# A change to a kernel

A Trainium2 kernel in Tile. Each change is traced through the code before it is run; then its result is given, and at the end why.

## The inputs

From the reference program:

~~~python
D_MODEL = 1024
BATCH = 1
SEQ = 512
DEPTH = 2
CHUNK = 64
PLE_DIM = 256
NORM_EPS = 1e-6
N_EVEN = (DEPTH + 1) // 2
N_ODD = DEPTH // 2
A_HEADS = 8
A_HEAD_DIM = 64
A_KV_DIM = 64
A_WIDTH = A_HEADS * A_HEAD_DIM
IDX_HEADS = 4
IDX_DIM = 64
TOPK_MAX = 256
B_HEADS = 8
B_HEAD_DIM = 64
B_WIDTH = B_HEADS * B_HEAD_DIM
DECAY_LORA = 64
AAA_LORA = 64
GATE_LORA = 128
RWKV_GN_EPS = 64e-5
A_COLS = (A_WIDTH, A_KV_DIM, A_KV_DIM, IDX_HEADS * IDX_DIM, IDX_DIM, IDX_HEADS)
B_COLS = (B_WIDTH, B_WIDTH, B_WIDTH, DECAY_LORA, AAA_LORA, GATE_LORA)
A_TOTAL = sum(A_COLS)
B_TOTAL = sum(B_COLS)
MIX_WIDTH = A_WIDTH + B_WIDTH
C_INNER = 2 * D_MODEL
C_HEADS = 4
C_HEAD_DIM = C_INNER // C_HEADS
C_CONV = 4
C_QKV_BLOCK = 4
C_GN_EPS = 1e-5
FFN_HIDDEN = -(-(8 * D_MODEL) // (3 * 256)) * 256
kernel_name = "hybrid_dsa_rwkv7_mlstm_trunk"
~~~

The reference program's inputs, by name, type and shape:

~~~text
x: float32 [1, 512, 1024]
p: float32 [2, 1, 512, 256]
mix_norm: float32 [2, 1024]
a_q_gain: float32 [1, 64]
a_k_gain: float32 [1, 64]
w_in_e: float32 [1, 1024, 2756]
b_mu: float32 [1, 1792]
b_w0: float32 [1, 512]
b_w2: float32 [1, 64, 512]
b_a0: float32 [1, 512]
b_a2: float32 [1, 64, 512]
b_g2: float32 [1, 128, 512]
b_k_k: float32 [1, 512]
b_k_a: float32 [1, 512]
b_r_k: float32 [1, 8, 64]
b_gn_g: float32 [1, 512]
b_gn_b: float32 [1, 512]
w_out_e: float32 [1, 1024, 1024]
c_w_up: float32 [1, 1024, 4096]
c_conv_w: float32 [1, 4, 1, 2048]
c_conv_b: float32 [1, 2048]
c_wq: float32 [1, 512, 4, 4]
c_wk: float32 [1, 512, 4, 4]
c_wv: float32 [1, 512, 4, 4]
c_w_if: float32 [1, 6144, 8]
c_b_i: float32 [1, 4]
c_b_f: float32 [1, 4]
c_mh_g: float32 [1, 2048]
c_skip: float32 [1, 2048]
c_w_down: float32 [1, 2048, 1024]
ffn_norm: float32 [2, 1024]
ffn_w_gate: float32 [2, 1024, 2816]
ffn_w_up: float32 [2, 1024, 2816]
ffn_w_down: float32 [2, 2816, 1024]
ple_w: float32 [2, 256, 1024]
ple_norm: float32 [2, 1024]
ple_w_gate: float32 [2, 1024, 1024]
~~~

## The kernel

This version passes the check below. Parts that the changes do not touch are left out, as marked.

~~~python
from collections import deque
from contextlib import ExitStack, contextmanager
import numpy as np
import concourse.bass as bass
import concourse.tile as tile
from concourse import mybir
F32 = mybir.dt.float32
F32R = mybir.dt.float32r
I32 = mybir.dt.int32
AF = mybir.ActivationFunctionType
OP = mybir.AluOpType
AX = mybir.AxisListType
PSUM = bass.MemoryType.PSUM
DRAM = bass.MemoryType.DRAM
P = 128
S = 512
# ... lines 17 to 22 left out
NT = S // P
# ... lines 24 to 28 left out
VECS = [("mix_norm0", 8), ("mix_norm1", 8), ("ffn_norm0", 8), ("ffn_norm1", 8),
        ("ple_norm0", 8), ("ple_norm1", 8), ("mu", 14), ("w0", 4), ("a0", 4), ("kk", 4), ("ka", 4),
        ("rk", 4), ("gng", 4), ("gnb", 4), ("qg", 1), ("kg", 1), ("cw", 64), ("cb", 16), ("mhg", 16), ("skip", 16)]
# ... lines 32 to 37 left out
def tl(c, n=P):
    return slice(c * n, (c + 1) * n)
class Trunk:
    def __init__(self, ctx, tc, a):
# ... lines 42 to 47 left out
        self.dram = pool("scratch", 1, space=DRAM)
        self.slots = deque()
        self.slot_of = {}
        self.kept = self.due = self.xhi = None
        self.xd = self.dram.tile([KD, P, S], F32, name="xd")
        self.ped = self.dram.tile([KD, P, S], F32, name="ped")
        self.more(pool("arena", 1), SLOTS)
        self.first_rows()
    def more(self, pool, n):
        self.slots.extend((pool, f"{pool.name}{i}") for i in range(n))
    def take(self, name="t", dt=F32):
        slot = self.slots.popleft()
        t = slot[0].tile([P, S], dt, name=name, tag=slot[1], bufs=1)
        self.slot_of[id(t)] = t, slot
        return t
    def takes(self, n, name="t", dt=F32):
        return [self.take(name, dt) for _ in range(n)]
    def pair(self, name):
        return self.takes(2, name, F32R)
    def give(self, *tiles):
        if self.kept is not None:
            self.kept.extend(tiles)
            return
        for t in tiles:
            self.slots.append(self.slot_of.pop(id(t))[1])
    def first_rows(self):
        self.vecs = self.cpool.tile([P, NV], F32, name="vecs")
        self.nc.sync.dma_start(self.vecs, self.a["vecs"])
    def constants(self):
        nc, cp = self.nc, self.cpool
        self.ones = cp.tile([P, P], F32, name="ones")
        nc.vector.memset(self.ones, 1.0)
        def tri(m, op):
            nc.gpsimd.affine_select(out=m, in_=self.ones, compare_op=op, fill=0.0, base=0,
# ... lines 82 to 100 stand in the diff
        self.heads = lambda j: hsel[:, j]
        nc.gpsimd.memset(hsel, 0.0)
        self.hblk = cp.tile([P, P], F32, name="hblk")
        nc.gpsimd.memset(self.hblk, 0.0)
        for b in range(2):
            for j in range(4):
                nc.gpsimd.memset(hsel[64 * b:64 * b + 64, j, 2 * j + b:2 * j + b + 1], 1.0)
            nc.gpsimd.memset(self.hblk[64 * b:64 * b + 64, 64 * b:64 * b + 64], 1.0)
        self.center = cp.tile([P, P], F32, name="center")
        nc.vector.scalar_tensor_tensor(self.center, self.hblk, -1.0 / 64, self.ident, op0=OP.mult, op1=OP.add)
        self.causal = cp.tile([P, 2 * P], F32, name="causal")
        nc.gpsimd.memset(self.causal[:, :P], 0.0)
        nc.gpsimd.affine_select(out=self.causal[:, P:], in_=self.ones, compare_op=OP.is_ge, fill=0.0, base=0,
                                pattern=[[1, P]], channel_multiplier=-1)
        own = cp.tile([P, 19], F32, name="own")
        self.ka1, self.mu1, self.qkg = own[:, 0:4], own[:, 4:18], own[:, 18:19]
        nc.vector.tensor_scalar(self.ka1, self.vec("ka", 0, 4), -1.0, 1.0, op0=OP.mult, op1=OP.add)
        nc.vector.tensor_scalar(self.mu1, self.vec("mu", 0, 14), -1.0, 1.0, op0=OP.mult, op1=OP.add)
        nc.vector.tensor_tensor(self.qkg, self.vec("qg"), self.vec("kg"), op=OP.mult)
    def vec(self, name, i=0, n=1):
        c = VCOL[name] + i
        return self.vecs[:, c:c + n]
    def aux(self, name="aux"):
        return self.paux.tile([P, S], F32, name=name, tag="aux", bufs=self.naux)
    def bank(self, name):
        return self.pmm.tile([P, S], F32, name=name, tag="mm", bufs=self.nmm)
    @contextmanager
    def later(self, by):
        p = self.tc.cur_priority
        self.tc.cur_priority = p + by
        yield
        self.tc.cur_priority = p
    def weights(self, src, n):
        nc = self.nc
        raw = self.wraw.tile([P, n], F32, name="wraw", tag="wraw")
        nc.sync.dma_start(raw, src)
        hi = self.wsp.tile([P, n], F32R, name="whi", tag="whi")
        lo = self.wsp.tile([P, n], F32R, name="wlo", tag="wlo")
        nc.scalar.copy(hi, raw)
        self.wlo_engine.tensor_tensor(lo, raw, hi.bitcast(F32), op=OP.subtract)
        return hi, lo
    def split(self, hi, lo, src):
        self.nc.scalar.copy(hi, src)
# ... lines 144 to 148 left out
    def stack(self, st, src, half):
        a, b = (slice(64 * i, 64 * i + 64) for i in (half, 1 - half))
        self.nc.scalar.copy(st[a], src[a])
# ... lines 152 to 155 left out
    def project(self, src, xhi, xlo, m=P, cols=None):
        nc = self.nc
        n = len(xhi)
        outs, runs = [], {}
        for run in cols or [slice(0, S)]:
# ... lines 161 to 173 left out
        if xhi is self.xhi and self.due:
# ... lines 175 to 177 left out
    def rsqrt(self, v, n, name):
# ... lines 179 to 186 left out
        for _ in range(3):
# ... lines 188 to 203 left out
    def sums(self, groups, sel, ps=None):
        nc = self.nc
        ps = self.aux("sums") if ps is None else ps
        for i in range(len(groups[0])):
            for g, tiles in enumerate(groups):
                self.quarter(ps, g, sel(i), tiles[i], i == 0, i == len(tiles) - 1)
        return self.turned(ps)
    def quarter(self, ps, g, left, right, start, stop):
        self.nc.tensor.matmul(ps[32 * g:32 * g + 32, :P], left, right, start=start, stop=stop,
                              tile_position=(0, 32 * g))
    def turned(self, ps):
        nc = self.nc
        rows = self.sm.tile([P, P], F32, name="rows", tag="rows")
        nc.scalar.copy(rows, ps[:, :P])
        nc.tensor.transpose(ps[:, P:2 * P], rows, self.ident)
        return ps[:, P:2 * P].rearrange("p (g n) -> p g n", n=32)
    def spread(self, v, copy=None):
# ... lines 221 to 223 left out
        (copy or nc.vector.tensor_copy)(e.rearrange("p (c n k) -> p c n k", c=NT, n=n),
                                        v.unsqueeze(3).to_broadcast([P, NT, n, P // n]))
        ps = self.aux("spread")
# ... lines 227 to 235 left out
    def norm_split(self, m, gain):
        nc = self.nc
        g = self.vec(gain, m)
        hi, lo = self.pair("x")
# ... lines 240 to 243 left out
    def norm_square(self, m):
        nc = self.nc
        if m == 0:
            nc.scalar.activation(self.acc, self.x[m], AF.Square)
        else:
            sq = self.take()
            nc.scalar.activation(sq, self.x[m], AF.Square)
            nc.gpsimd.tensor_tensor(self.acc, self.acc, sq, op=OP.add)
            self.give(sq)
# ... lines 253 to 256 left out
    def norm_rms(self, acc, ps=None):
        nc = self.nc
        ps = self.sums([[acc[:, tl(c)]] for c in range(NT)], lambda i: self.ones[:, :32], ps)
# ... lines 260 to 262 left out
        pb = self.spread(r.unsqueeze(2))
        self.rstd = self.take()
        nc.scalar.copy(self.rstd, pb)
# ... lines 266 to 268 left out
    def load_x(self, src=None):
        self.x = self.takes(KD)
        for m in range(KD):
            self.nc.sync.dma_start(self.x[m], (self.a["x"] if src is None else src)[m])
    def even(self):
        nc, a = self.nc, self.a
        with ExitStack() as ctx:
            self.rp = ctx.enter_context(self.tc.tile_pool(name="even", bufs=1))
            four = lambda name: self.rp.tile([P, 4, S], F32, name=name)
            self.Rt, self.bonus, self.gate = four("Rt"), four("bonus"), four("gate")
# ... lines 279 to 296 left out
    def first(self):
        nc, a = self.nc, self.a
        runs = [(a["w_ikw"], 68), (a["w_in"][14], P), (a["w_in"][15], P)]
        self.norm_begin()
        self.x = self.takes(KD)
        raws = {}
        def load_w(i, half):
            src, m = runs[i]
            raw = raws[i, half] = self.take()
            nc.sync.dma_start(raw[:, :4 * m], src[:, 4 * m * half:4 * m * half + 4 * m])
# ... lines 307 to 312 left out
        outs = [self.aux("mm") for _ in runs]
        for k in range(KD):
            self.norm_split(k, "mix_norm0")
            for i, (_, m) in enumerate(runs):
                half, c = divmod(k, 4)
                if c == 0:
                    raw = raws[i, half]
                    n = 4 * m
                    raws[i, half] = hi, lo = self.pair("w")
                    nc.scalar.copy(hi[:, :n], raw[:, :n])
                    nc.vector.tensor_tensor(lo[:, :n], raw[:, :n], hi[:, :n].bitcast(F32), op=OP.subtract)
                    self.give(raw)
                hi, lo = raws[i, half]
# ... lines 326 to 330 left out
        for hl in raws.values():
# ... lines 332 to 335 left out
        self.norm_rms(self.acc, self.ppo.tile([P, S], F32, name="ss", tag="po", bufs=1))
        self.give(*self.x)
        tiles = []
        for (_, m), ps in zip(runs, outs):
# ... lines 340 to 342 left out
    def taken(self, i, m=P, src=None):
        o = self.take()
        ps = self.project(self.a["w_in"][i] if src is None else src, self.xhi, self.xlo, m)
# ... lines 346 to 354 left out
    def in_proj(self, ikw, *iq):
        nc, a = self.nc, self.a
        lora = self.takes(2)
# ... lines 358 to 366 left out
        sg, av = self.takes(4), self.takes(4)
        sigmoids = []
        for j in range(4):
            ps = self.aux("decay")
            nc.tensor.matmul(ps, lora[0][:, tl(j)], wa, start=True, stop=True)
            sigmoids.append(nc.scalar.activation(sg[j], ps, AF.Sigmoid, bias=self.vec("w0", j)))
            ps = self.aux("a")
# ... lines 374 to 381 left out
        inv = self.takes(4)
# ... lines 383 to 385 left out
        with self.tc.issue_after(last.ins):
            for j in range(4):
                nc.scalar.activation(inv[j], sg[j], AF.Exp, scale=EXP_HALF)
                nc.scalar.activation(dec[j], sg[j], AF.Exp, scale=-EXP_HALF)
                nc.scalar.copy(self.PL[:, :, j], dec[j].rearrange("p (n t) -> p n t", t=64)[:, :, 63])
        self.give(self.reset)
        self.KK, self.Bt, self.Kt = [], [], []
        def key(j, ks):
            d3 = dec[j].rearrange("p (n t) -> p n t", t=64)
            sq = self.take()
            nc.scalar.activation(sq, ks, AF.Square, scale=self.vec("kk", j))
            ps = self.sums([[sq[:, tl(c)]] for c in range(NT)], self.heads)
            self.give(sq)
            v = self.sm.tile([P, 8], F32, name="kkv", tag="kkv")
            nc.vector.tensor_scalar(v.rearrange("p (c n) -> p c n", n=2), ps[:, :, :2], 1e-24, None, op0=OP.max)
            pb = self.spread(self.rsqrt_act(v, 8, "rk").rearrange("p (c n) -> p c n", c=NT), nc.scalar.copy)
            kk, bt, kt = self.takes(3)
            self.KK.append(kk)
            self.Bt.append(bt)
            self.Kt.append(kt)
            nc.gpsimd.tensor_tensor(bt, av[j], inv[j], op=OP.mult)
# ... lines 407 to 412 left out
            nc.gpsimd.tensor_tensor(kt, av[j], inv[j], op=OP.mult)
# ... lines 414 to 418 left out
        self.give(*inv)
# ... lines 420 to 433 left out
        for j in range(4):
            rs = self.shifted(j)
            nc.gpsimd.tensor_tensor(self.Rt[:, j], rs, dec[j], op=OP.mult)
            nc.vector.scalar_tensor_tensor(self.bonus[:, j], rs, self.vec("rk", j), av[j], op0=OP.mult, op1=OP.mult)
# ... lines 438 to 442 left out
        for j in range(4):
            gp = self.aux("gate")
            nc.tensor.matmul(gp, g2[:, tl(j)], xg, start=True, stop=True)
            bp = self.aux("bonus")
            bo, gate = self.bonus[:, j], self.gate[:, j]
            nc.tensor.matmul(bp, self.hblk, bo, start=True, stop=True)
            nc.vector.tensor_tensor(bo, bp, vs[j], op=OP.mult)
            nc.scalar.copy(gate, gp)
            nc.vector.scalar_tensor_tensor(bo, bo, self.vec("gnb", j), gate, op0=OP.add, op1=OP.mult)
            nc.scalar.mul(gate, gate, self.vec("gng", j))
        self.give(xg, g2)
        self.V = []
        for c in range(NT):
            ps = self.aux("vtok")
            for j in range(4):
                nc.tensor.matmul(ps[:, tl(j)], vs[j][:, tl(c)], self.center, start=True, stop=True)
            self.V.append(self.take())
            nc.scalar.copy(self.V[c], ps)
# ... lines 461 to 463 left out
    def scores(self):
        nc = self.nc
        iwt = self.rp.tile([P, NT, 4], F32, name="iwt")
        for c in range(1, NT):
            pt = self.aux("pt")
# ... lines 469 to 474 left out
        ik = self.pair("ik")
        for hp in (0, 64):
            nc.scalar.copy(ik[0][hp:hp + 64], self.ikw[0:64])
# ... lines 478 to 480 left out
        for c in range(1, NT):
# ... lines 482 to 484 left out
            for h in range(4):
                ps = self.aux("logit")
# ... lines 487 to 497 left out
    def choose(self, c, i):
# ... lines 499 to 504 left out
        else:
            nc.vector.tensor_scalar(acc, acc, -2.9e38, MASKED, op0=OP.is_gt, op1=OP.mult)
    def rms_heads(self, tiles, name):
        nc = self.nc
        n = 2 * len(tiles)
        sqs = self.takes(len(tiles))
        for sq, t in zip(sqs, tiles):
            nc.scalar.activation(sq, t, AF.Square)
        ps = self.sums([[sq[:, tl(c)] for sq in sqs] for c in range(NT)], self.heads)
# ... lines 514 to 518 left out
    def keys_in(self):
        nc = self.nc
        kv = self.taken(16)
        rk = self.rms_heads([kv], "rkk")
        yield
        k2, self.vt = self.takes(2)
        vt = self.vt
        nc.scalar.copy(k2[0:64], kv[0:64])
        nc.scalar.copy(k2[64:128], kv[0:64])
        pb = self.spread(rk[:, :, 0:1])
        nc.vector.scalar_tensor_tensor(k2, pb, self.qkg, k2, op0=OP.mult, op1=OP.mult)
        self.k2 = self.pair("k2")
        self.split(*self.k2, k2)
        self.give(k2)
        for c in range(NT):
            pt = self.aux("pt")
            nc.tensor.transpose(pt[:, :P], kv[:, tl(c)], self.ident)
            nc.scalar.copy(vt[:, 64 * c:64 * c + 64], pt[:, 64:128])
        self.give(kv)
    def attend(self):
# ... lines 539 to 542 left out
        yield
        self.ya = [self.pair("ya") for _ in range(4)]
        halves = [slice(0, 64), slice(64, 128)]
        po = {}
        def probs(n, c):
            return [self.big[n % 3][:, S * hp:S * hp + P * (c + 1)] for hp in range(2)]
        def score(n, c, j):
# ... lines 550 to 555 left out
            for hp, pr in enumerate(probs(n, c)):
                s = st[:, tl(hp)]
                self.stack(s, self.q[j][:, tl(c)], hp)
                if ps is None or c > 1:
# ... lines 560 to 567 left out
            for hp, pr in enumerate(probs(n, c)):
                nc.scalar.activation(pr, pr, AF.Exp, scale=rq[:, hp:hp + 1], bias=mx[:, hp:hp + 1],
                                     accum_out=rs[:, hp:hp + 1])
            nc.vector.reciprocal(rs, rs)
            for hp, pr in enumerate(probs(n, c)):
                nc.vector.tensor_scalar(pr, pr, rs[:, hp:hp + 1], None, op0=OP.mult)
        turned = {}
        def turn(n, c, j):
            w = P * (c + 1)
            turned[n] = []
            pt = None
            for hp, pr in enumerate(probs(n, c)):
                o = 256 * hp if c < 2 else 0
                if pt is None or c > 1:
                    pt, pT = self.bank("pt"), self.take()
                for s in range(c + 1):
                    nc.tensor.transpose(pt[:, o + P * s:o + P * s + P], pr[:, tl(s)], self.ident)
                nc.scalar.copy(pT[:, o:o + w], pt[:, o:o + w])
                turned[n].append((pT, o))
        def values(n, c, j):
            if j == 0:
                po[c] = self.ppo.tile([P, S], F32, name="po", tag="po", bufs=1)
            pts = turned.pop(n)
            for s in range(c + 1):
                for r, (pT, o) in zip(halves, pts):
                    nc.tensor.matmul(po[c][r, tl(j)], self.vt[:, 64 * s:64 * s + 64], pT[:, o + P * s:o + P * s + P],
                                     start=s == 0, stop=s == c)
            self.give(pts[0][0])
            if c > 1:
                self.give(pts[1][0])
            if j == 3:
                for i, (hi, lo) in enumerate(self.ya):
                    self.split(hi[:, tl(c)], lo[:, tl(c)], po[c][:, tl(i)])
        todo = [(n, *divmod(n, 4)) for n in range(16)]
        for n in range(16 + 3):
            for f, lag in ((score, 0), (turn, 2), (values, 3)):
                if 0 <= n - lag < 16:
# ... lines 605 to 619 stand in the diff
        nc = self.nc
# ... lines 621 to 628 stand in the diff
                nc.sync.dma_start(ab[p0:p0 + 8].rearrange("h (s t) -> s h t", t=32),
                                  r3[32 * b:32 * b + 32, :, 32 * (b % 2):32 * (b % 2) + 32])
        nc.sync.dma_start(self.big[1][:, :1024], ab)
    def solve(self):
        nc = self.nc
        two = lambda t: t[:, :1056].rearrange("p (e r) -> p e r", r=528)[:, :, :512].rearrange(
            "p e (s t) -> p e s t", t=32)[:, :, :, :16]
        x, u, w = two(self.big[0]), two(self.big[1]), self.big[2]
        nc.gpsimd.memset(self.big[0][:, :1056], 0.0)
        nc.gpsimd.memset(self.big[0][:, :1024:33], 1.0)
        for s in range(14, -1, -1):
            n = 15 - s
            w4 = w[:, :2 * n * n].rearrange("p (e c t) -> p e c t", e=2, t=n)
            nc.vector.tensor_tensor(w4, x[:, :, s + 1:, s + 1:],
                                    u[:, :, s, s + 1:].unsqueeze(2).to_broadcast([P, 2, n, n]), op=OP.mult)
            last = nc.vector.tensor_reduce(x[:, :, s + 1:, s], w4, axis=AX.X, op=OP.add, negate=True)
        tb = self.dram.tile([P, 32 * 32], F32, name="tb")
        nc.sync.dma_start(tb, self.big[0][:, :1024])
        self.invt = self.takes(2, "invt")
        for i, t in enumerate(self.invt):
            for b in range(4):
                p0 = 32 * b + 16 * i
                nc.sync.dma_start(t[32 * b:32 * b + 32].rearrange("t (m s) -> t m s", s=32),
                                  tb[p0:p0 + 16].rearrange("m (t s) -> t m s", s=32))
        self.invs, self.offs = [None, None], [None, None]
        self.inv, self.off = [None] * NT, [None] * NT
        return last
    def corner(self, two):
        nc = self.nc
        d, dt = self.take("d"), self.invt[two]
        raw = [self.raws[2 * two + i].rearrange("s (h t) -> s h t", t=64) for i in range(2)]
        nc.vector.transpose(d, dt)
        f = self.take()
        ps = self.aux("half")
        for n in range(16):
            for b in range(4):
                r, o = slice(32 * b, 32 * b + 16), 32 * (b % 2)
                nc.tensor.matmul(ps[32 * b:32 * b + 32, tl(n, 32)], raw[n // 8][r, n % 8, o:o + 32], dt[r, tl(n, 32)],
                                 start=True, stop=True, tile_position=(32 * b, 32 * b))
        nc.scalar.activation(f, ps, AF.Identity, scale=self.mlate)
        yield
        ps = self.aux("half")
        for n in range(16):
            for b in range(4):
                r = slice(32 * b, 32 * b + 32)
                nc.tensor.matmul(ps[r, tl(n, 32)], f[r, tl(n, 32)], d[r, tl(n, 32)], start=True, stop=True,
                                 tile_position=(32 * b, 32 * b))
        inv = self.take("inv")
        nc.vector.tensor_tensor(inv, d, ps, op=OP.subtract)
        nc.vector.transpose(dt, inv)
        yield
        ps = self.aux("corner")
        for n in range(16):
            for b in (0, 64):
                nc.tensor.matmul(ps[b + 32:b + 64, tl(n, 32)], raw[n // 8][b:b + 32, n % 8, 32:64],
                                 dt[b:b + 32, tl(n, 32)], start=True, stop=True, tile_position=(b, b + 32))
        nc.scalar.copy(f[32:64], ps[32:64])
        nc.vector.tensor_copy(f[96:128], ps[96:128])
        yield
        ps = self.aux("corner")
        for n in range(16):
            for b in (0, 64):
                nc.tensor.matmul(ps[b:b + 32, tl(n, 32)], f[b + 32:b + 64, tl(n, 32)], inv[b + 32:b + 64, tl(n, 32)],
                                 start=True, stop=True, tile_position=(b + 32, b))
        off = d
        nc.scalar.mul(off[0:32], ps[0:32], -1.0)
        nc.vector.tensor_scalar(off[64:96], ps[64:96], -1.0, None, op0=OP.mult)
        self.invs[two], self.offs[two] = inv, off
        for i in range(2):
            c = 2 * two + i
# ... lines 699 to 713 stand in the diff
            self.nc.tensor.transpose(ps[:, tl(j)], src[j][:, tl(c)], self.ident)
        return ps
    def rwkv(self):
        self.r = [{} for _ in range(NT)]
        self.state = None
        def chain(*gens):
            for g in gens:
                yield from g
        def front(c):
            return chain(self.r_in(c), *([self.corner(c // 2)] if c % 2 == 0 else []), self.r_apply(c),
                         self.r_read(c))
        def back(c):
            return chain(self.r_step(c), self.r_out(c))
        at = chain(self.attend(), self.mixes())
        em = self.embed(0)
        done = object()
        def merge(main, *rest):
            due = [0.0] * len(rest)
            while next(main, done) is not done:
                for i, (g, n) in enumerate(rest):
                    due[i] += n
                    while due[i] >= 1:
                        due[i] -= 1
                        next(g, None)
        next(em)
        merge(front(0), (at, 1.2), (em, 0.6))
        for c in range(1, NT):
            b = back(c - 1)
            merge(front(c), (b, 1), (at, 0.7 if c < 3 else 0.8), (em, 0.05))
            merge(b, (at, 1))
        merge(back(NT - 1), (at, 0.5), (em, 0.3))
        for _ in chain(at, em):
            pass
    def r_in(self, c):
        nc, r = self.nc, self.r[c]
        r["B"], r["K"] = Bk, Kk = self.takes(2)
# ... lines 750 to 759 stand in the diff
        yield
        for g in range(2):
            ps = self.aux("akv")
            for h in range(4 * g, 4 * g + 4):
                for k in (slice(0, 64), slice(64, 128)):
                    nc.tensor.matmul(ps[k, tl(h % 4, 64)], ak[k, tl(h, 64)], self.V[c][k, tl(h, 64)],
                                     start=True, stop=True)
            nc.scalar.copy(z4[g][:, :, 64:128], ps[:, :256].rearrange("p (h k) -> p h k", k=64))
            yield
        self.give(ak)
        nc.scalar.copy(Bk, self.tokens(self.Bt, c))
        yield
        nc.scalar.copy(Kk, self.tokens(self.Kt, c))
# ... lines 773 to 854 stand in the diff
                lambda h: X[h // 4][:, P * (h % 4) + 64:P * (h % 4) + 128])
# ... lines 856 to 882 stand in the diff
        nc.vector.tensor_scalar(v.rearrange("p (j n) -> p j n", n=2), ps[:, :, :2], 1.0 / 64, 64e-5, op0=OP.mult, op1=OP.add)
        rv = self.rsqrt_act(v, 8, "rv").rearrange("p (j n) -> p j n", n=2)
        yield
        yield
        pb = self.spread(rv)
        nc.vector.tensor_tensor(y, y, pb, op=OP.mult)
        b3 = self.bonus[:, :, tl(c)]
        (nc.gpsimd if c < NT - 1 else nc.vector).tensor_tensor(b3, y3, b3, op=OP.add)
# ... lines 891 to 897 stand in the diff
        nc, a = self.nc, self.a
        self.give(*self.k2, self.vt, *self.bias)
        self.load_x()
        for m in range(KD):
            ps = self.project(a["w_out"][m][:, :S], *zip(*self.ya))
            nc.vector.tensor_tensor(self.x[m], self.x[m], ps, op=OP.add)
            yield
    def out_proj(self, after):
        nc, a = self.nc, self.a
        self.norm_begin()
        for m in range(KD):
            ps = self.project(a["w_out"][m][:, S:], *zip(*self.yb))
            nc.vector.tensor_tensor(self.x[m], self.x[m], ps, op=OP.add)
            self.norm_tile(m, after)
        self.norm_end()
        for hl in self.ya + self.yb:
            self.give(*hl)
    def odd(self, after):
        self.up_proj()
        self.mlstm_gates()
        self.H = [{} for _ in range(4)]
        self.wlo_engine = self.nc.gpsimd
        steps = {"k": self.m_scores, "z": self.m_gate, "n": self.m_num, "t": self.m_tail, "d": self.m_down}
        for s in "k0 z0 n0 k1 t0 z1 n1 d0 k2 t1 z2 n2 d1 k3 t2 z3 n3 t3 d2".split():
            if s == "d0":
                self.load_x(self.xd)
            if s == "t3":
                em = self.embed(1)
                for _ in range(4):
                    next(em)
            steps[s[0]](int(s[1]))
        for _ in em:
            pass
# ... lines 931 to 934 left out
    def fold_maps(self):
        nc, a = self.nc, self.a
        raw, rec, prod = self.takes(3)
        nc.sync.dma_start(raw[:, :192], a["c_qkv"])
        wif = self.take()
        nc.sync.dma_start(wif[:, :384], a["c_w_if"])
        w4 = [raw[:, tl(w, 64)].rearrange("p (q i j) -> p q i j", i=4, j=4) for w in range(3)]
        r4 = rec[:, :384].rearrange("p (q i n) -> p q i n", i=4, n=24)
        gates = self.take()
        def total(out, n):
            nc.vector.tensor_reduce(out, prod[:, :4 * n].rearrange("p (n j) -> p n j", j=4), axis=AX.X, op=OP.add)
        for w in range(3):
            for q in range(4):
                g = wif[:, 128 * w + 32 * q:128 * w + 32 * q + 32].rearrange("p (j g) -> p g j", g=8)
                nc.vector.tensor_tensor(prod[:, tl(q)].rearrange("p (i g j) -> p i g j", i=4, j=4),
                                        w4[w][:, q].unsqueeze(2).to_broadcast([P, 4, 8, 4]),
                                        g.unsqueeze(1).to_broadcast([P, 4, 8, 4]), op=OP.mult)
# ... lines 952 to 955 left out
        for q in range(4):
            nc.vector.tensor_tensor(prod[:, tl(q, 64)].rearrange("p (i l j) -> p i l j", i=4, j=4),
                                    w4[0][:, q].unsqueeze(2).to_broadcast([P, 4, 4, 4]),
                                    w4[1][:, q].unsqueeze(1).to_broadcast([P, 4, 4, 4]), op=OP.mult)
        total(gates[:, :64], 64)
        nc.vector.tensor_copy(r4[:, :, :, 16:20], gates[:, :64].rearrange("p (q i l) -> p q i l", i=4, l=4))
        nc.vector.tensor_copy(r4[:, :, :, 20:24], w4[2])
        rows = self.dram.tile([16 * P, 24], F32, name="maps")
        nc.sync.dma_start(rows.rearrange("(p r) n -> p (r n)", r=16), rec[:, :384])
        self.give(raw, wif, rec, prod, gates)
# ... lines 966 to 972 left out
        nc.gpsimd.affine_select(out=self.mblk, in_=self.ones[:, :32], compare_op=OP.is_ge, fill=0.0, base=0,
                                pattern=[[-4, 32]], channel_multiplier=1)
        nc.gpsimd.affine_select(out=self.mblk, in_=self.mblk, compare_op=OP.is_ge, fill=0.0, base=3,
                                pattern=[[4, 32]], channel_multiplier=-1)
    def block_diagonal(self, out, rows):
        self.nc.gpsimd.tensor_tensor(
            out.rearrange("p (t b l) -> p t b l", b=32, l=4), rows.unsqueeze(2).to_broadcast([P, 4, 32, 4]),
            self.mblk.unsqueeze(1).unsqueeze(3).to_broadcast([P, 4, 32, 4]), op=OP.mult)
    def up_proj(self):
        nc, a = self.nc, self.a
        self.xm, self.xc = self.takes(16), self.takes(16)
        self.gps = self.paux.tile([P, S], F32, name="gates", tag="gates", bufs=1)
        nc.tensor.matmul(self.gps[:, :P], self.ones, self.causal[:, :P], start=True, stop=False)
        def gates(i):
            for w, src in enumerate((self.xc[i], self.xm[i])):
                for c in range(NT):
                    nc.tensor.matmul(self.gps[32 * c:32 * c + 8, :P], self.maps[:, i, tl(w, 8)], src[:, tl(c)], start=False,
                                     stop=i == 15 and w == 1, tile_position=(0, 32 * c))
# ... lines 991 to 1003 left out
    def mlstm_gates(self):
# ... lines 1005 to 1010 left out
        nc.scalar.copy(rows[:, :P], self.gps[:, :P])
        pg = self.aux("gt")
        nc.tensor.transpose(pg[:, :P], rows[:, :P], self.ident)
        self.give(rows)
        nc.vector.tensor_tensor(g, pg[:, :P].rearrange("p (c n) -> p c n", n=32)[:, :, :8],
                                bif.unsqueeze(1).to_broadcast([P, NT, 8]), op=OP.add)
# ... lines 1017 to 1031 left out
        pi, pf = self.aux("gi"), self.aux("gf")
# ... lines 1033 to 1035 left out
        rows = self.takes(5)
        one, F, A, M, E = (r[:4] for r in rows)
        nc.vector.memset(one, 1.0)
        nc.scalar.copy(E, pf[:4])
# ... lines 1040 to 1045 left out
        self.mrow = self.dram.tile([4, S], F32, name="mrow")
        nc.sync.dma_start(self.mrow, M)
        pa = self.aux("ga")
# ... lines 1049 to 1052 left out
        nc.scalar.copy(self.ae, pa[:, :32])
        self.give(*rows)
    def m_gate(self, h):
        nc = self.nc
        self.H[h]["z"] = zs = self.takes(4)
# ... lines 1058 to 1063 left out
    def m_scores(self, h):
        nc, a, H = self.nc, self.a, self.H[h]
        xc = self.xc[4 * h:4 * h + 4]
        xhi, xlo = self.takes(4, "xchi", F32R), self.takes(4, "xclo", F32R)
        for i in range(4):
            self.split(xhi[i], xlo[i], xc[i])
        whi, wlo = self.pair("qk")
        self.block_diagonal(whi, self.qkhi[:, tl(h, 4)].bitcast(F32))
        self.block_diagonal(wlo, self.qklo[:, tl(h, 4)].bitcast(F32))
        qhi, qlo = self.takes(4, "qhi", F32R), self.takes(4, "qlo", F32R)
        for i in range(4):
            ps = self.aux("q")
# ... lines 1076 to 1082 left out
        nc.sync.dma_start(Mb, self.mrow[h:h + 1].to_broadcast([P, S]))
        H["p"], H["pt"], H["at"] = [], [], []
        pd = self.paux.tile([P, S], F32, name="den", tag="gates", bufs=1)
        for c in range(NT):
            o = min(P * c, 256)
            n = S - o
            H["at"].append(o)
            ps = self.aux("S")
# ... lines 1091 to 1103 left out
            if c < 3:
                both = self.pair("p")
# ... lines 1106 to 1115 left out
    def m_num(self, h):
# ... lines 1117 to 1120 left out
        vhi, vlo = self.takes(4, "vhi", F32R), self.takes(4, "vlo", F32R)
        for c in range(NT):
            ps = self.aux("v")
# ... lines 1124 to 1126 left out
            nc.vector.tensor_reduce(mean, ps, axis=AX.X, op=OP.add, negate=True)
# ... lines 1128 to 1132 left out
        for i in range(4):
            ps = self.aux("num")
# ... lines 1135 to 1141 left out
            nc.scalar.copy(num[i], ps)
            if i == 0:
                nc.gpsimd.tensor_tensor(acc, num[i], num[i], op=OP.mult)
            else:
                sq = self.take()
                nc.scalar.activation(sq, ps, AF.Square)
                nc.gpsimd.tensor_tensor(acc, acc, sq, op=OP.add)
                self.give(sq)
# ... lines 1150 to 1152 left out
    def m_tail(self, h):
# ... lines 1154 to 1163 left out
        pb = self.spread(self.rsqrt(d, NT, "hn").unsqueeze(2))
        H["y"] = []
        for i in range(4):
# ... lines 1167 to 1171 left out
            hi, lo = self.pair("y")
# ... lines 1173 to 1175 left out
    def m_down(self, h, after=None):
        nc, a, H = self.nc, self.a, self.H[h]
        for m in range(KD):
            ps = self.project(a["c_w_down"][h, m], *zip(*H["y"]))
# ... lines 1180 to 1184 left out
    def ffn(self, i, after):
        nc, a = self.nc, self.a
        h = []
        for j in range(NH):
# ... lines 1189 to 1192 left out
            gt, ut = self.takes(2)
# ... lines 1194 to 1197 left out
            hi, lo = self.pair("h")
# ... lines 1199 to 1203 left out
        for m in range(KD):
            ps = self.project(a["ffn_w_down"][i, m], *zip(*h))
# ... lines 1206 to 1210 left out
    def embed(self, i):
        nc, a = self.nc, self.a
        ph = []
        for k in range(2):
            raw = self.take()
            hi, lo = self.pair("p")
            nc.sync.dma_start(raw, a["p"][i, k])
            self.split(hi, lo, raw)
            self.give(raw)
            ph.append((hi, lo))
        self.pe = []
        for m in range(KD):
            ps = self.project(a["ple_w"][i, m], *zip(*ph))
            e = self.take("pe")
            nc.scalar.copy(e, ps)
# ... lines 1226 to 1230 left out
            yield
        for hl in ph:
            self.give(*hl)
    def ple(self, i, after):
# ... lines 1235 to 1246 left out
        whole, halves = slice(0, S), [slice(0, S // 2), slice(S // 2, S)]
        for m in range(KD):
# ... lines 1249 to 1252 left out
            if after:
                gated(m, self.project(w, xhi, xlo), whole, nc.gpsimd)
# ... lines 1255 to 1257 left out
            elif m < KD - 1:
                gated(m, self.project(w, xhi, xlo), whole, nc.gpsimd if m < KD - 2 else nc.vector)
                rstd = self.rstd
                nc.sync.dma_start(a["out"][m], self.x[m])
            else:
                for cols, pg in zip(halves, self.project(w, xhi, xlo, cols=halves)):
# ... lines 1264 to 1269 left out
def trunk(tc, a, stages=("even", "odd")):
    nc = tc.nc
    with ExitStack() as ctx:
        t = Trunk(ctx, tc, a)
        t.wlo_engine = nc.vector
        def banks(ctx, mm, aux):
            t.nmm, t.naux = mm, aux
# ... lines 1277 to 1283 left out
        t.more(ctx.enter_context(tc.tile_pool(name="more", bufs=1)), MORE)
# ... lines 1285 to 1310 left out
def pack(inp):
    a = {}
    a["x"] = inp["x"][0].T.reshape(KD, P, S)
    a["p"] = inp["p"][:, 0].transpose(0, 2, 1).reshape(2, 2, P, S)
# ... lines 1315 to 1348 left out
def kernel(**inputs):
# ... lines 1350 to 1354 left out
    a["out"] = nc.dram_tensor("out_0_dram", (KD, P, S), F32, kind="ExternalOutput").ap()
# ... lines 1356 to 1359 left out
    return np.ascontiguousarray(y.reshape(D, S).T).reshape(1, S, D)
~~~

## The check

Each version is built for the chip and then run in the instruction-level simulator with its race detector on. The run must end, and the outputs must be finite and agree with the reference within bounds. A version can fail by a data race, a semaphore race, a deadlock, NaN or inf, wrong values, a read of memory that it has not written, or a refusal by the build. The simulator fills memory that was never written with NaN and refuses most reads of bytes that still belong to an earlier tile. Tile gives a tile its slot at its first write; tiles of one tag take their slots in the order in which the code first writes them, while other ready work may be reordered; a deadlock over slots is found when the kernel is built.

## Change 1, to the kernel above

~~~diff
--- before.py
+++ after.py
@@ -82,19 +82,14 @@
                                     pattern=[[1, P]], channel_multiplier=-1)
             return m
         self.ident = tri(cp.tile([P, P], F32, name="ident"), OP.is_equal)
-        self.mincl = cp.tile([P, P], F32, name="mincl")
-        tri(self.mincl, OP.is_ge)
-        nc.gpsimd.memset(self.mincl[0:64, 64:128], 0.0)
+        self.mincl = cp.tile([P, 64], F32, name="mincl")
+        self.mstrict = cp.tile([P, 64], F32, name="mstrict")
         work = self.take()
-        tri(work[:, :P], OP.is_gt)
-        self.mstrict = cp.tile([P, 64], F32, name="mstrict")
-        for r in (slice(0, 64), slice(64, 128)):
-            nc.gpsimd.tensor_copy(self.mstrict[r], work[r, r])
+        for i, (m, op) in enumerate(((self.mincl, OP.is_ge), (self.mstrict, OP.is_gt))):
+            tri(work[:, tl(i)], op)
+            for r in (slice(0, 64), slice(64, 128)):
+                nc.gpsimd.tensor_copy(m[r], work[r, P * i + r.start:P * i + r.stop])
         self.give(work)
-        self.mdiag = cp.tile([P, 4], F32, name="mdiag")
-        nc.gpsimd.memset(self.mdiag, 0.0)
-        for b in range(4):
-            nc.gpsimd.memset(self.mdiag[32 * b:32 * b + 32, b:b + 1], 1.0)
         self.mlate = cp.tile([P, 1], F32, name="mlate")
         nc.vector.tensor_reduce(self.mlate, self.ident.rearrange("p (b t) -> p b t", t=32)[:, :, 16:], axis=AX.XY, op=OP.add)
         hsel = cp.tile([P, 4, 32], F32, name="hsel")
@@ -605,15 +600,19 @@
                     f(*todo[n - lag])
                     yield
         self.give(*self.q)
-    def pair_products(self, left, right, c, g):
-        ps = self.aux("pair")
-        r = slice(64 * g, 64 * g + 64)
-        for j in range(4):
-            for i in range(2):
-                t = slice(P * c + 64 * i, P * c + 64 * i + 64)
-                self.nc.tensor.matmul(ps[64 * i:64 * i + 64, tl(j, 64)], left[j][r, t], right[j][r, t],
-                                      start=True, stop=True)
-        return ps[:, :256].rearrange("p (j t) -> p j t", t=64)
+    def pair_products(self, lefts, right, c):
+        ps = [self.aux("pair") for _ in range(2)]
+        for l, left in enumerate(lefts):
+            for j in range(4):
+                o = slice(256 * l + 64 * j, 256 * l + 64 * j + 64)
+                for i in range(2):
+                    t = slice(P * c + 64 * i, P * c + 64 * i + 64)
+                    for g in range(2):
+                        r = slice(64 * g, 64 * g + 64)
+                        self.nc.tensor.matmul(ps[g][64 * i:64 * i + 64, o], left[j][r, t], right[j][r, t],
+                                              start=True, stop=True)
+        n = len(lefts)
+        return [p[:, :256 * n].rearrange("p (l j t) -> p l j t", j=4, t=64) for p in ps]
     def parity(self, t, g):
         return t.rearrange("p (j g t) -> p j g t", g=2, t=64)[:, :, g]
     def pairs_ab(self):
@@ -621,8 +620,8 @@
         self.raws = self.takes(NT, "raw")
         ab = self.dram.tile([P, 32 * 32], F32, name="ab")
         for c, raw in enumerate(self.raws):
-            for g in range(2):
-                nc.scalar.copy(self.parity(raw, g), self.pair_products(self.Bt, self.KK, c, g))
+            for g, ps in enumerate(self.pair_products([self.Bt], self.KK, c)):
+                nc.scalar.copy(self.parity(raw, g), ps[:, 0])
             r3 = raw.rearrange("s (h t) -> s h t", t=64)
             for b in range(4):
                 p0 = b * 32 + c * 8
@@ -699,15 +698,6 @@
             self.inv[c], self.off[c] = (t[:, tl(i, 256)].rearrange("p (h t) -> p h t", t=32) for t in (inv, off))
         self.give(dt, f, *self.raws[2 * two:2 * two + 2])
         yield
-    def expand(self, out, c, g):
-        nc = self.nc
-        o4 = out.rearrange("s (h b t) -> s h b t", b=4, t=32)
-        h = slice(4 * g, 4 * g + 4)
-        nc.gpsimd.tensor_tensor(o4, self.inv[c][:, h].unsqueeze(2).to_broadcast([P, 4, 4, 32]),
-                                self.mdiag.unsqueeze(1).unsqueeze(3).to_broadcast([P, 4, 4, 32]), op=OP.mult)
-        for b in (0, 2):
-            r = slice(32 * b, 32 * b + 32)
-            nc.gpsimd.tensor_copy(o4[r, :, b + 1], self.off[c][r, h])
     def tokens(self, src, c):
         ps = self.aux("tok")
         for j in range(4):
@@ -750,10 +740,11 @@
         ak = self.take()
         r["z"] = self.takes(2)
         z4 = [z.rearrange("p (h k) -> p h k", k=P) for z in r["z"]]
-        for g in range(2):
-            nc.vector.tensor_tensor(self.parity(ak, g), self.pair_products(self.Kt, self.KK, c, g),
-                                    self.mstrict.unsqueeze(1).to_broadcast([P, 4, 64]), op=OP.mult)
-            yield
+        for g, ps in enumerate(self.pair_products([self.Kt], self.KK, c)):
+            nc.vector.tensor_tensor(self.parity(ak, g), ps[:, 0], self.mstrict.unsqueeze(1).to_broadcast([P, 4, 64]),
+                                    op=OP.mult)
+        yield
+        yield
         psk = self.tokens(self.KK, c)
         for g in range(2):
             nc.scalar.copy(z4[g][:, :, 0:64], psk[:, tl(g, 256)].rearrange("p (h k) -> p h k", k=64))
@@ -773,82 +764,94 @@
         yield
     def r_apply(self, c):
         nc, r = self.nc, self.r[c]
-        z, tt = r["z"], self.takes(2, "tt")
+        z, inv, off = r["z"], self.inv[c], self.off[c]
         r["X"] = self.takes(2)
+        ps = [self.aux("apply") for _ in range(2)]
         for g in range(2):
-            self.expand(tt[g], c, g)
+            for i in range(4):
+                for b in range(4):
+                    s = slice(32 * b, 32 * b + 32)
+                    nc.tensor.matmul(ps[g][s, tl(i)], inv[s, 4 * g + i], z[g][s, tl(i)], start=i == 0,
+                                     stop=i == 3 and b % 2 == 0,
+                                     tile_position=(32 * b, 32 * b))
         for g in range(2):
-            ps = self.aux("apply")
             for i in range(4):
-                nc.tensor.matmul(ps[:, tl(i)], tt[g][:, tl(i)], z[g][:, tl(i)], start=True, stop=True)
-            nc.scalar.mul(r["X"][g], ps, -1.0)
-            yield
-        self.give(*z, *tt)
+                for b in (0, 2):
+                    s, o = slice(32 * b, 32 * b + 32), slice(32 * b + 32, 32 * b + 64)
+                    nc.tensor.matmul(ps[g][o, tl(i)], off[s, 4 * g + i], z[g][s, tl(i)], start=False, stop=i == 3,
+                                     tile_position=(32 * b, 32 * b + 32))
+            nc.scalar.mul(r["X"][g], ps[g], -1.0)
+        yield
+        yield
+        self.give(*z)
     def r_read(self, c):
         r = self.r[c]
         Rt = [self.Rt[:, j] for j in range(4)]
-        mask = self.mincl.rearrange("p (b t) -> p b t", t=64).unsqueeze(1).to_broadcast([P, 4, 2, 64])
-        for name, left in (("rb", self.Bt), ("rk", self.Kt)):
-            r[name] = self.takes(2)
-            for g in range(2):
-                self.nc.vector.tensor_tensor(
-                    r[name][g].rearrange("p (j b t) -> p j b t", b=2, t=64),
-                    self.pair_products(left, Rt, c, g).unsqueeze(2).to_broadcast([P, 4, 2, 64]), mask, op=OP.mult)
-                yield
+        mask = self.mincl.unsqueeze(1).unsqueeze(1).to_broadcast([P, 2, 4, 64])
+        r["rbk"] = self.takes(2)
+        for t, ps in zip(r["rbk"], self.pair_products([self.Bt, self.Kt], Rt, c)):
+            self.nc.vector.tensor_tensor(t.rearrange("p (l j t) -> p l j t", j=4, t=64), ps, mask, op=OP.mult)
+            yield
+        yield
+        yield
         if c == NT - 1:
             self.give(*self.KK, *self.Bt, *self.Kt, *self.invs, *self.offs)
     def r_step(self, c):
         nc, r = self.nc, self.r[c]
-        Bk, Kk, V = r["B"], r["K"], self.V[c]
+        Bk, Kk, V, rbk = r["B"], r["K"], self.V[c], r["rbk"]
         head = lambda h: (h // 2, slice(64 * (h % 2), 64 * (h % 2) + 64))
+        chunks = [slice(0, 64), slice(64, 128)]
         W, U = self.WU(c)
-        ps = self.aux("q")
-        for h in range(8):
+        ps = [self.aux("gh") for _ in range(2)]
+        each = [(i, k, h) for j in range(4) for i, k in enumerate(chunks) for h in (2 * j, 2 * j + 1)]
+        for n in range(0, 16, 4):
+            for left, right in ((Bk, None), (Kk, V)):
+                for i, k, h in each[n:n + 4]:
+                    j, p = head(h)
+                    nc.tensor.matmul(ps[i][p, 256 + 64 * j:320 + 64 * j], left[k, tl(h, 64)],
+                                     U(h)[k] if right is None else right[k, tl(h, 64)],
+                                     start=n == 0 and right is None,
+                                     stop=n == 12 and right is not None and not (c or i))
+            for i, k, h in each[n:n + 4]:
+                j, p = head(h)
+                if c or i:
+                    nc.tensor.matmul(ps[i][p, tl(j, 64)], W(h)[k], Bk[k, tl(h, 64)], start=False, stop=n == 12)
+        gh = self.takes(2)
+        for i in range(2):
+            o = 0 if c or i else 256
+            nc.scalar.copy(gh[i][:, o:], ps[i][:, o:])
+        yield
+        r["q"] = q = self.take()
+        ps = [self.aux("q") for _ in range(2)]
+        for i, k, h in each:
             j, p = head(h)
-            nc.tensor.matmul(ps[p, tl(j)], W(h), r["rb"][h % 2][:, tl(h // 2)], start=True, stop=True)
-        r["q"] = q = self.take()
-        nc.vector.tensor_tensor(q.rearrange("p (j t) -> p j t", t=P), ps.rearrange("p (j t) -> p j t", t=P),
-                                self.Rt[:, :, tl(c)], op=OP.add)
+            nc.tensor.matmul(ps[i][p, tl(j, 64)], W(h)[k], rbk[h % 2][k, tl(j, 64)], start=True, stop=True)
+        q4 = q.rearrange("p (j i t) -> p j i t", i=2, t=64)
+        for i in range(2):
+            nc.vector.tensor_tensor(q4[:, :, i], ps[i][:, :256].rearrange("p (j t) -> p j t", t=64),
+                                    self.Rt[:, :, P * c + 64 * i:P * c + 64 * i + 64], op=OP.add)
         yield
         r["S"] = [self.state]
         for i in range(2):
             n = 2 * c + i
-            k = slice(64 * i, 64 * i + 64)
-            ps = self.aux("gh")
-            for j in range(4):
-                two = [(h, head(h)[1]) for h in (2 * j, 2 * j + 1)]
-                o = slice(256 + 64 * j, 256 + 64 * j + 64)
-                for h, p in two:
-                    nc.tensor.matmul(ps[p, o], Bk[k, tl(h, 64)], U(h)[k], start=True, stop=False)
-                for h, p in two:
-                    nc.tensor.matmul(ps[p, o], Kk[k, tl(h, 64)], V[k, tl(h, 64)], start=False, stop=True)
-                if n:
-                    for h, p in two:
-                        nc.tensor.matmul(ps[p, tl(j, 64)], W(h)[k], Bk[k, tl(h, 64)], start=True, stop=True)
             new = self.take()
             pl = self.PL[:, n].unsqueeze(2).to_broadcast([P, 4, 64])
             s3 = new[:, :256].rearrange("p (j v) -> p j v", v=64)
+            sh = gh[i][:, 256:]
             if n:
-                gh = self.take()
-                nc.scalar.copy(gh, ps)
-                yield
                 ps = self.aux("step")
                 state = self.state
                 for h in range(8):
                     j, p = head(h)
-                    nc.tensor.matmul(ps[p, tl(j, 64)], gh[p, tl(j, 64)], state[p, tl(j, 64)],
+                    nc.tensor.matmul(ps[p, tl(j, 64)], gh[i][p, tl(j, 64)], state[p, tl(j, 64)],
                                      start=True, stop=True)
-                sh = gh[:, 256:]
                 nc.vector.tensor_tensor(sh, sh, state[:, :256], op=OP.add)
                 nc.vector.tensor_tensor(sh, sh, ps[:, :256], op=OP.add)
-                nc.vector.tensor_tensor(s3, sh.rearrange("p (j v) -> p j v", v=64), pl, op=OP.mult)
-                self.give(gh)
-            else:
-                nc.vector.tensor_tensor(s3, ps[:, 256:].rearrange("p (j v) -> p j v", v=64), pl, op=OP.mult)
+            nc.vector.tensor_tensor(s3, sh.rearrange("p (j v) -> p j v", v=64), pl, op=OP.mult)
             self.state = new
             r["S"].append(new)
             yield
-        self.give(Bk, Kk)
+        self.give(Bk, Kk, *gh)
     def WU(self, c):
         X = self.r[c]["X"]
         return (lambda h: X[h // 4][:, P * (h % 4):P * (h % 4) + 64],
@@ -856,27 +859,35 @@
     def r_out(self, c):
         nc, r = self.nc, self.r[c]
         W, U = self.WU(c)
-        rb, rk, q, states = r["rb"], r["rk"], r["q"], r["S"]
+        rbk, q, states = r["rbk"], r["q"], r["S"]
         if c == NT - 1:
             self.yb = [self.pair("yb") for _ in range(4)]
             for j in range(4):
                 self.split(*(t[:, :P * c] for t in self.yb[j]), self.bonus[:, j, :P * c])
-        ps = self.aux("y")
-        for j in range(4):
-            two = [(h, slice(64 * (h % 2), 64 * (h % 2) + 64)) for h in (2 * j, 2 * j + 1)]
-            for h, p in two:
-                nc.tensor.matmul(ps[p, tl(j)], U(h), rb[h % 2][:, tl(j)], start=True, stop=False)
-            for h, p in two:
-                nc.tensor.matmul(ps[p, tl(j)], self.V[c][:, tl(h, 64)], rk[h % 2][:, tl(j)], start=False, stop=False)
-            for i in range(2):
-                k = slice(P * j + 64 * i, P * j + 64 * i + 64)
-                for h, p in two:
-                    if states[i] is not None:
-                        nc.tensor.matmul(ps[p, k], states[i][p, tl(j, 64)], q[p, k], start=False, stop=i == 1)
+        ps = [self.aux("y") for _ in range(2)]
+        chunks = [slice(0, 64), slice(64, 128)]
+        state = [x is not None for x in states]
+        for l in range(2):
+            for j in range(4):
+                for i, k in enumerate(chunks):
+                    for h in (2 * j, 2 * j + 1):
+                        left = U(h)[k] if l == 0 else self.V[c][k, tl(h, 64)]
+                        nc.tensor.matmul(ps[i][chunks[h % 2], tl(j, 64)], left,
+                                         rbk[h % 2][k, 256 * l + 64 * j:256 * l + 64 * j + 64],
+                                         start=l == j == 0, stop=l == 1 and j == 3 and not state[i])
+        for i in range(2):
+            for j in range(4):
+                for p in chunks:
+                    if state[i]:
+                        nc.tensor.matmul(ps[i][p, tl(j, 64)], states[i][p, tl(j, 64)],
+                                         q[p, P * j + 64 * i:P * j + 64 * i + 64], start=False, stop=j == 3)
         y, sq = self.takes(2)
         y3 = y.rearrange("p (j t) -> p j t", t=P)
-        nc.scalar.activation(sq, ps, AF.Square)
-        nc.vector.tensor_tensor(y3, ps.rearrange("p (j t) -> p j t", t=P), self.gate[:, :, tl(c)], op=OP.mult)
+        y4, sq4 = (t.rearrange("p (j i t) -> p j i t", i=2, t=64) for t in (y, sq))
+        for i in range(2):
+            yi = ps[i][:, :256].rearrange("p (j t) -> p j t", t=64)
+            nc.scalar.activation(sq4[:, :, i], yi, AF.Square)
+            nc.vector.tensor_tensor(y4[:, :, i], yi, self.gate[:, :, P * c + 64 * i:P * c + 64 * i + 64], op=OP.mult)
         yield
         ps = self.sums([[sq[:, tl(j)]] for j in range(4)], self.heads)
         v = self.sm.tile([P, 8], F32, name="var", tag="var")
@@ -891,7 +902,7 @@
         if c == NT - 1:
             for j in range(4):
                 self.split(*(t[:, tl(c)] for t in self.yb[j]), b3[:, j])
-        self.give(y, sq, *rb, *rk, q, *r["X"], self.V[c], *(s for s in states[:2] if s is not None))
+        self.give(y, sq, *rbk, q, *r["X"], self.V[c], *(s for s in states[:2] if s is not None))
         if c == NT - 1:
             self.give(self.state)
     def mixes(self):
~~~

### Trace

1. Hunks in order.
- `constants`: `mincl` shrinks to [P,64]; both masks are copied from `work`; `mdiag` is removed.
- `pair_products`: two `aux` tiles, one per `g`, up to 512 columns.
- `pairs_ab`, `r_in`: new call form.
- `expand` and its GpSimd work are removed.
- `r_apply`: 32×32 tile matmuls into two `aux` tiles, with new start/stop flags.
- `r_read`: `rbk`, two tiles, layout (l j t).
- `r_step`: two `gh` banks, two `q` banks, `gh` tiles held to the end.
- `r_out`: two `y` banks, one per chunk.

2. Masks. `tri` fills `work[:, 0:128]` with `is_ge` and `work[:, 128:256]` with `is_gt`. For i=1, r=64:128, the copy reads columns 192:256, the lower diagonal block. The old `mincl` had the upper right block zeroed by memset and the lower left zero by the triangle, so the diagonal blocks hold all of it. Each GpSimd copy stays on the partitions that were written, and Tile places the waits. No printed line still names `mdiag`.

3. `pair_products`. With two lefts, `o` runs from 0:64 (l=0, j=0) to 448:512 (l=1, j=3): 512 fp32, one 2 KiB bank. The operands sit on partitions `64*g`, so row tile 0 writes only `ps[0]` and row tile 64 only `ps[1]`. All are start/stop single matmuls, and the cleared bits leave data alone. `ps[:, 0]` is [P,4,64], matching `parity`. In `r_read` the view `t` is [P,2,4,64], as are `ps` and `mask`.

4. `r_apply`, flags. First loop, g=0: i=0 starts on quadrants b=0..3 at columns 0:128; i=1..3 have `start=False` on cleared bits and overwrite. Second loop: b=0 adds onto quadrant 1 and b=2 onto quadrant 3, where bits are set. The values equal the old `tt`, whose block (b, b+1) was `off`. Stops: quadrants 0 and 2 at i=3 of the first loop, quadrants 1 and 3 at i=3 of the second.

5. `r_apply`, row tiles. Do two row tiles write the same bank × quadrant unordered? Quadrant 1 of `ps[1]` is written by `inv[s, ...]` at `tile_position=(32, 32)` and later by `off[s, ...]` at `(0, 32)`: row tiles 32 and 0, same 32×32 mode, the same bytes. The Trainium skill, "PSUM — Partial Sum Buffer", states that two TensorE writes from different row tiles of one tiling mode into one bank × quadrant collide unless software separates them. Tile gives two TensorE instructions queue order only. The old code had one full-array matmul per output, so the pattern is new.

6. Distances in issue order. The first loop issues 32 matmuls: 1–16 to `ps[0]`, 17–32 to `ps[1]`. The second issues 33–40 to `ps[0]`, 41–48 to `ps[1]`. For `ps[0]` quadrant 1, row tile 32 last writes at number 14 and row tile 0 first at 33. For `ps[1]` these are 30 and 41. Between them lie matmuls that reuse occupied tiles: 37 uses `(0, 32)`, as does 35, and 30 uses `(32, 32)` as did 14. The Trainium skill, "TensorE: Matmul & The Clock Gate", states that matmuls start and end in program order and that a weight load overlaps running matmuls only on a different row group. So 33 on row group 0 follows 29 on row group 0, which follows 14 in completion; 41 follows 39, which ends after 30. That order separates both pairs, with no semaphore. The passing `corner` has one row tile per quadrant and does not decide the matter.

7. `r_step`, the `gh` banks. `each` runs (i=0,h=0), (0,1), (1,0), (1,1) for j=0. Operands on `k` = chunk i write `ps[i]`, so each bank has one row tile. At n=0 the `Bk` matmuls start on both halves `p` of both banks at columns 256:320; `Kk` adds; `W` at columns 0:64 overwrites on cleared bits. At n=4 (j=1) `Bk` with `start=False` overwrites 320:384 and `Kk` adds. At n=12 columns 448:512 and 192:256 are written. For c=0, i=0 no `W` matmul runs, the stop falls on `Kk`, and the copy takes `o = 256`. `gh[0][:, :256]` is read only under `if n`, and n=0 there, so no unwritten byte is read.

8. `q`. `W(h)[k]` and `rbk[h % 2][k, tl(j, 64)]` share partitions `k`; l=0 is `Bt`, the old `rb`. The old zero blocks of the mask are replaced by the slice `k`. `q4[:, :, i]` covers columns 128j+64i, matching the `Rt` slice.

9. `r_out`, first loop. `ps[i][chunks[h % 2], tl(j, 64)]` takes operands on `k = chunks[i]`, one row tile per bank. `start=l == j == 0` fires once per half of each bank; j=1..3 overwrite at l=0, and l=1 accumulates with columns 256+64j, the old `rk`. `states[0]` is None only for c=0, where the stop moves to l=1, j=3.

10. `r_out`, state loop. Operands are `states[i][p]` and `q[p]`, output `ps[i][p]`, so the row tile is `p`. In `ps[0]`, partitions 64:128 were written from row tile 0 and now from row tile 64; in `ps[1]`, partitions 0:64 from row tile 64 and now from row tile 0. All are 64×64 tiles, one mode. The old `U` and `V` matmuls contracted over all 128 partitions, so this too is new. The last four of the first loop are (i0,h6), (i0,h7), (i1,h6), (i1,h7): row tiles 0, 0, 64, 64.
- c≥1: the state loop begins `ps[0][0:64]` row 0, then `ps[0][64:128]` row 64. The latter shares quadrants with (i0,h7), and follows (i1,h7) on the same tile (64,64), which ends after (i0,h7).
- c=0: `state[0]` is false, so the loop begins with i=1, j=0, p=0:64: row tile 0 into `ps[1][0:64, 0:64]`. Two instructions earlier (i1,h6) wrote `ps[1][0:64, 192:256]` from row tile 64. Between them stands only (i1,h7), row tile 64, other quadrants. No semaphore joins them, and different row groups run concurrently.

11. Could a data wait separate them? The state matmul waits on VectorE for `states[1]` and `q`, both produced in `r_step`, from nothing in this first loop. That wait does not follow the completion of (i1,h6). Disjoint columns do not help, since the collision is by bank × quadrant. This is an unordered same-bank pair in `r_out(0)`.

12. Slots. Each pair of `aux` tiles is written and read within one generator stretch, except in `r_read`, which yields holding `ps[1]` while others allocate; its reader needs only its own matmuls and a `take` slot. `naux` and `SLOTS` are set in lines left out. `tt` and two `r_read` tiles go, one more `gh` stays, so SBUF demand falls.

13. Weighing. Values, shapes and first reads close in steps 2–4 and 7–9. The pairs of step 6 are separated by reuse of a row group. The pair in step 10 for c=0 has no separating instruction and occurs in code order on every run. A slot deadlock cannot be shown from the printed lines. The forecast is a PSUM bank conflict, at the latest in `r_out(0)`.

Verdict before the run: it fails with a data race (chance of passing: 42 in 100).

### Result

The version failed with a data race.

~~~text
PsumBankConflict: PSUM bank conflict (core 0): PE WRITE(apply_2468) and the earlier PE WRITE(apply_2468) both use PSUM bank 6, partitions 32-63, and nothing orders them: the earlier instruction is PE instruction #1054 and engine PE is only synchronized with PE instructions through #1039. PSUM collision: two Tensor Engine matmuls from different row tiles (stationary operands at SBUF partitions 32 and 0, tiling mode 32x32) write the same PSUM bank quadrant (partitions 32-63 and 32-63) without ordering. The PE array runs different row tiles of one tiling mode concurrently; on trn2 this is NRT error 1004 (PSUM_COLLISION) at 4 or more fp32 columns per matmul and silently wrong sums at 1-2 columns.
Prior Instruction I-2483 :  PE Matmult out=[dt.float32@apply_2468_set+16768:[[512, 32], [1, 128]]] in=[dt.float32@t_1904_set+16768:[[512, 32], [1, 128]], dt.float32@inv_2327_set+16480:[[512, 32], [1, 32]]] start_tensor_calc=False stop_tensor_calc=False tile_size=(32, 32) tile_position=(32, 32) 
Current Instruction I-2502 :  PE Matmult wait:S[Activation_49]>=239 out=[dt.float32@apply_2468_set+16384:[[512, 32], [1, 128]]] in=[dt.float32@t_1904_set:[[512, 32], [1, 128]], dt.float32@d_2173_set:[[512, 32], [1, 32]]] start_tensor_calc=False stop_tensor_calc=False tile_size=(32, 32) tile_position=(0, 32) 
~~~

## Trying a fix

The prior write, I-2483, is the `inv` product b=1, i=3: row tile 32, offset 16768 = 32*512 + 384. The current one, I-2502, is the first `off` product, b=0, i=0: row tile 0, offset 16384. The distance of 19 matches numbers 14 and 33 of step 6, so the tile is `ps[0]`. Step 6's reuse of row groups orders nothing here: PE is synchronized only through #1039, before #1054. The change set this off by accumulating `off` with `start=False` into `inv`'s quadrants. A repair has to give each row tile its own bank quadrant and add outside PSUM. `r_out` has the same slip, as step 10 says: `states[i][p]` uses row tile p in banks written from row tile i. It needs the same cure.

~~~diff
--- before.py
+++ after.py
@@ -767,19 +767,20 @@
         z, inv, off = r["z"], self.inv[c], self.off[c]
         r["X"] = self.takes(2)
-        ps = [self.aux("apply") for _ in range(2)]
         for g in range(2):
+            ps, low = self.aux("apply"), self.aux("low")
             for i in range(4):
                 for b in range(4):
                     s = slice(32 * b, 32 * b + 32)
-                    nc.tensor.matmul(ps[g][s, tl(i)], inv[s, 4 * g + i], z[g][s, tl(i)], start=i == 0,
-                                     stop=i == 3 and b % 2 == 0,
+                    nc.tensor.matmul(ps[s, tl(i)], inv[s, 4 * g + i], z[g][s, tl(i)], start=True, stop=True,
                                      tile_position=(32 * b, 32 * b))
-        for g in range(2):
             for i in range(4):
                 for b in (0, 2):
                     s, o = slice(32 * b, 32 * b + 32), slice(32 * b + 32, 32 * b + 64)
-                    nc.tensor.matmul(ps[g][o, tl(i)], off[s, 4 * g + i], z[g][s, tl(i)], start=False, stop=i == 3,
+                    nc.tensor.matmul(low[o, tl(i)], off[s, 4 * g + i], z[g][s, tl(i)], start=True, stop=True,
                                      tile_position=(32 * b, 32 * b + 32))
-            nc.scalar.mul(r["X"][g], ps[g], -1.0)
+            x = r["X"][g]
+            nc.scalar.mul(x, ps, -1.0)
+            for o in (slice(32, 64), slice(96, 128)):
+                nc.vector.tensor_tensor(x[o], x[o], low[o], op=OP.subtract)
         yield
         yield
@@ -865,7 +866,20 @@
             for j in range(4):
                 self.split(*(t[:, :P * c] for t in self.yb[j]), self.bonus[:, j, :P * c])
-        ps = [self.aux("y") for _ in range(2)]
         chunks = [slice(0, 64), slice(64, 128)]
         state = [x is not None for x in states]
+        y, sq = self.takes(2)
+        y3 = y.rearrange("p (j t) -> p j t", t=P)
+        y4, sq4 = (t.rearrange("p (j i t) -> p j i t", i=2, t=64) for t in (y, sq))
+        past = self.aux("past")
+        for i in range(2):
+            for j in range(4):
+                for p in chunks:
+                    if state[i]:
+                        nc.tensor.matmul(past[p, 256 * i + 64 * j:256 * i + 64 * j + 64], states[i][p, tl(j, 64)],
+                                         q[p, P * j + 64 * i:P * j + 64 * i + 64], start=True, stop=True)
+        for i in range(2):
+            if state[i]:
+                nc.scalar.copy(y4[:, :, i], past[:, tl(i, 256)].rearrange("p (j t) -> p j t", t=64))
+        ps = [self.aux("y") for _ in range(2)]
         for l in range(2):
             for j in range(4):
@@ -875,16 +889,10 @@
                         nc.tensor.matmul(ps[i][chunks[h % 2], tl(j, 64)], left,
                                          rbk[h % 2][k, 256 * l + 64 * j:256 * l + 64 * j + 64],
-                                         start=l == j == 0, stop=l == 1 and j == 3 and not state[i])
-        for i in range(2):
-            for j in range(4):
-                for p in chunks:
-                    if state[i]:
-                        nc.tensor.matmul(ps[i][p, tl(j, 64)], states[i][p, tl(j, 64)],
-                                         q[p, P * j + 64 * i:P * j + 64 * i + 64], start=False, stop=j == 3)
-        y, sq = self.takes(2)
-        y3 = y.rearrange("p (j t) -> p j t", t=P)
-        y4, sq4 = (t.rearrange("p (j i t) -> p j i t", i=2, t=64) for t in (y, sq))
+                                         start=l == j == 0, stop=l == 1 and j == 3)
         for i in range(2):
             yi = ps[i][:, :256].rearrange("p (j t) -> p j t", t=64)
+            if state[i]:
+                nc.vector.tensor_tensor(y4[:, :, i], yi, y4[:, :, i], op=OP.add)
+                yi = y4[:, :, i]
             nc.scalar.activation(sq4[:, :, i], yi, AF.Square)
             nc.vector.tensor_tensor(y4[:, :, i], yi, self.gate[:, :, P * c + 64 * i:P * c + 64 * i + 64], op=OP.mult)
~~~

Each quadrant of `ps`, `low`, `past` and the `y` banks now has one row tile, and VectorE adds one PSUM operand to one in SBUF. `low` is read only on the quadrants it holds; for c=0 the unwritten half of `past` is skipped. At most two `aux` tiles are needed together, as in `pair_products`, and no arena tile is added. What remains is likely small: `naux` is left out, and flags in `r_step` have not yet run through the check. Chance of passing: 84 in 100.

The patched version passed the check.

The run confirms that `r_apply` and `r_out` pass with one row tile per bank quadrant; the patched version was not run on a chip. The patch cures the fault. Before the run it was said that a repair has to give each row tile its own bank quadrant and add outside PSUM. That is too strict: a wait by TensorE for the earlier writes to complete, before the other row tile writes the quadrant, would also order the pair. The patch gives up accumulating the `off` and state products in PSUM, for a bank `low` or `past` and additions in SBUF. The `r_out` hunk was not run alone, so the run does not prove that it was needed. The `r_step` flags passed too.

## Why change 1 failed

The rule comes from the message and from the Trainium skill, "PSUM — Partial Sum Buffer": TensorE writes from different row tiles of one tiling mode into one bank quadrant collide, and software must separate them. Queue order does not count. Before the change, `tt` held `inv` and `off` together and one full-array matmul made each output; in `r_out`, `U` and `V` contracted over all 128 partitions.

The hazard is real on trn2; whether this pair, with 18 matmuls between them, overlaps on a chip is not settled.

The trace in hindsight. The trace forecast the right kind of failure from the wrong place: step 13 blamed `r_out(0)`, which the failing run did not reach; the conflict came earlier, in `r_apply`.

Steps 5 and 6 located the pair, then closed it. Step 6, "That order separates both pairs", is false for that pair: the run finds nothing that orders it. It also omits that weight loads may be pulled ahead into the background buffer. Step 13 repeats it: "separated by reuse of a row group". The second pair of step 6, matmuls 30 and 41, and the c≥1 case of step 10 rest on the same argument; the failing run stopped before either, and the patched version no longer has them. Step 12 rested on left-out lines (`naux`, `SLOTS`); the result shows that the build found no slot deadlock.

To carry over. When matmuls work on row tiles of the array, list the row tile of every write to each bank quadrant, whether or not the writes accumulate or share columns. Two row tiles of one tiling mode need separate bank quadrants, or real synchronization between their writes to one quadrant; matmuls issued between them do not supply it.
